# A change to a kernel

A Trainium2 kernel in raw Bass. Each change is traced through the code before it is run; then its result is given, and at the end why.

## The inputs

From the reference program:

~~~python
D_MODEL = 1024
BATCH = 1
SEQ = 256
DEPTH = 2
N_EVEN = (DEPTH + 1) // 2
N_ODD = DEPTH // 2
RMS_EPS = 1e-6
DA_HEADS = 4
DA_HEAD_DIM = 64
DA_V_DIM = 2 * DA_HEAD_DIM
DA_QK_WIDTH = 2 * DA_HEADS * DA_HEAD_DIM
DA_V_WIDTH = DA_HEADS * DA_V_DIM
Q_BLOCK = 128
ROPE_THETA = 500000.0
ROT_DIM = DA_HEAD_DIM // 4
SUBLN_EPS = 1e-5
SC_WIDTH = 512
SC_GROUPS = 8
SC_KERNEL = 3
EVEN_IN_WIDTH = 2 * DA_QK_WIDTH + DA_V_WIDTH + 3 * SC_WIDTH
EVEN_MIX_WIDTH = DA_V_WIDTH + SC_WIDTH
DN_HEADS = 8
DN_HEAD_DIM = 128
DN_WIDTH = DN_HEADS * DN_HEAD_DIM
DN_CONV = 4
DN_CHUNK = 64
ODD_IN_WIDTH = 4 * DN_WIDTH + 2 * DN_HEADS
D_FF = 3584
N_EXPERTS = 8
TOP_K = 2
EXPERT_D_FF = 3584
MOE_BLOCK = 256
PLE_DIM = 256
kernel_name = "hybrid_diffattn_shortconv_gdn_moe_trunk"
~~~

The reference program's inputs, by name, type and shape:

~~~text
x: float32 [1, 256, 1024]
p: float32 [2, 1, 256, 256]
positions: int32 [1, 256]
ln_mix: float32 [2, 1024]
ln_ffn: float32 [2, 1024]
ln_ple: float32 [2, 1024]
ln_final: float32 [1024]
w_in_even: float32 [1, 1024, 3072]
w_out_even: float32 [1, 1024, 1024]
lam_q1: float32 [1, 64]
lam_k1: float32 [1, 64]
lam_q2: float32 [1, 64]
lam_k2: float32 [1, 64]
subln_gain: float32 [1, 128]
conv_w_short: float32 [1, 3, 512]
w_in_odd: float32 [1, 1024, 4112]
conv_w_qkv: float32 [1, 4, 3072]
a_log: float32 [1, 8]
dt_bias: float32 [1, 8]
onorm_gain: float32 [1, 128]
w_out_odd: float32 [1, 1024, 1024]
w1_dense: float32 [1, 1024, 3584]
w3_dense: float32 [1, 1024, 3584]
w2_dense: float32 [1, 3584, 1024]
w_router: float32 [1, 1024, 8]
w1_moe: float32 [1, 8, 1024, 3584]
w3_moe: float32 [1, 8, 1024, 3584]
w2_moe: float32 [1, 8, 3584, 1024]
w_ple_gate: float32 [2, 1024, 1024]
w_ple_proj: float32 [2, 256, 1024]
~~~

## The kernel

This version passes the check below. Parts that the changes do not touch are left out, as marked.

~~~python
import math
from contextlib import ExitStack
import numpy as np
import concourse.bass as bass
from concourse import mybir
F32 = mybir.dt.float32
F32R = mybir.dt.float32r
I32 = mybir.dt.int32
ALU = mybir.AluOpType
ACT = mybir.ActivationFunctionType
AX = mybir.AxisListType.X
P = 128
SEQ = 256
D = 1024
NT = SEQ // P
KC = D // P
# ... lines 17 to 29 left out
FF = 3584
FJ = FF // 512
NE = 8
MAX_OVER = 3
HALF_FJ = 2 * FJ
PIECE = 2048
# ... lines 36 to 41 stand in the diff
ROWS_IN = 16 * 7
SMALL_IN = 16 * 11
LEVELS = 7
C_ID, C_UP, C_ONE, C_IOTA, C_LEV = 0, 128, 256, 384, 512
# ... lines 46 to 53 left out
P_PROJ_E = P_MLP + 3 * HALF_FJ
P_GATE_E = P_PROJ_E + 2
P_QKV_O = P_GATE_E + 4
P_Z = P_QKV_O + 12
# ... lines 58 to 64 stand in the diff
    c[:, C_ID:C_ID + P] = np.eye(P)
    c[:, C_UP:C_UP + P] = i[:, None] <= i[None, :]
    c[:, C_ONE:C_ONE + P] = 1.0
# ... lines 68 to 78 left out
def up_down_order(steps):
    order = [(0, 0), (1, 0)]
    for j in range(1, steps):
        order += [(0, j), (1, j), (2, j - 1)]
# ... lines 83 to 89 stand in the diff
    with ctx:
        def sb(name, shape, dt=F32):
            return ctx.enter_context(nc.sbuf_tensor(name, shape, dt))
        def sem(name):
            return ctx.enter_context(nc.semaphore(name))
        raw = sb("raw", [P, RAW, PIECE])
        w_hi = sb("w_hi", [P, SPLIT, PIECE], F32R)
        w_lo = sb("w_lo", [P, SPLIT, PIECE], F32R)
        with ExitStack() as place:
            x_hi, x_lo = (place.enter_context(nc.sbuf_tensor(x, [P, KC * SEQ], F32R)) for x in ("x_hi", "x_lo"))
        second_hi = sb("second_hi", [P, KC * SEQ])
        second_lo = sb("second_lo", [P, KC * SEQ])
        h = sb("h", [P, NT, D])
        hn = sb("hn", [P, NT, D])
# ... lines 104 to 140 left out
        bec = sb("bec", [P, NT, HEADS_D])
        ealog = sb("ealog", [P, HEADS_D])
        l2n = yneg[:, :, :].rearrange("p t (q n) -> p t q n", q=2).rearrange("p t q n -> p q t n")
# ... lines 144 to 153 stand in the diff
        xs_hi, xs_lo = by_chunk(x_hi), by_chunk(x_lo)
        ident = con[:, C_ID:C_ID + P]
        upper = con[:, C_UP:C_UP + P]
        ones = con[:, C_ONE:C_ONE + P]
        iota = con[:, C_IOTA:C_IOTA + P]
# ... lines 159 to 167 left out
            def take(self, *dims, dt=F32):
                self.n += 1
                size = int(np.prod(dims))
                v = self.held.enter_context(nc.sbuf_tensor(f"{self.name}{self.n}", [P, size], dt))[:, :]
                if len(dims) == 1:
                    return v
                names = "abcd"[:len(dims)]
                return v.rearrange(f"p ({' '.join(names)}) -> p {' '.join(names)}",
                                   **dict(zip(names[1:], dims[1:])))
            def close(self):
                self.held.close()
        G_MIX, G_FFN, G_PLE, G_SUB, G_ON, G_CW = 0, 16, 32, 48, 49, 50
        GAIN_AT = [G_MIX, G_FFN, G_PLE, G_MIX + KC, G_FFN + KC, G_PLE + KC]
        ar = Area("even")
# ... lines 182 to 203 left out
        ar = Area("ff")
        sil = ar.take(2, 512)
        gated = ar.take(2, 512)
        g_hi = ar.take(2, 512, dt=F32R)
        g_lo = ar.take(2, 512, dt=F32R)
        sgm = hn
        ptmp = ar.take(2, 512)
        p_tok = ar.take(NT, PLE)
        p_hi = ar.take(2, SEQ, dt=F32R)
# ... lines 213 to 226 stand in the diff
        r_eq = ar.take(NT, NE * NE)
        r_rank = ar.take(NT, NE)
# ... lines 229 to 236 left out
        r_ov = ar.take(NE)
        r_w = ar.take(NE * NE)
        r_ord = ar.take(NE)
# ... lines 240 to 245 stand in the diff
        PADW = DN_TAPS - 1 + SEQ
        upo_flat = ar.take(2 * 4 * PADW)
        upo = upo_flat.rearrange("p (a b c) -> p a b c", a=2, b=4)
        def and_in(first, x, at, names, **dims):
            return first, x[:, at:at + HEADS_D * P].rearrange(names, **dims)
        LT = and_in(ar.take(HEADS_D, P), second_hi, 0, "p (h s) -> p h s", h=HEADS_D)
        X = and_in(ar.take(HEADS_D, P), second_hi, 1024, "p (h s) -> p h s", h=HEADS_D)
# ... lines 253 to 260 left out
        ktok = upo_flat[:, 0:NT * D].rearrange("p (t h d) -> p t h d", **by_tok)
# ... lines 262 to 268 left out
        raw_in = [sem(f"raw_in{i}") for i in range(RAW)]
        hi_rdy, lo_rdy = sem("hi_rdy"), sem("lo_rdy")
        piece_used = sem("piece_used")
# ... lines 272 to 310 left out
        m_sel, m_xg_ps, m_xhi, m_xlo, m_sT_ps, m_sT = (sem(x) for x in (
            "m_sel", "m_xg_ps", "m_xhi", "m_xlo", "m_sT_ps", "m_sT"))
        m_silu, m_gated, m_gTps, m_ghi, m_glo, m_ysb, m_sc, m_add = (sem(x) for x in (
            "m_silu", "m_gated", "m_gTps", "m_ghi", "m_glo", "m_ysb", "m_sc", "m_add"))
        gffn_in, m_hn, m_hhi, m_hlo, m_y0, m_yhi = (sem(x) for x in ("gffn_in", "m_hn", "m_hhi", "m_hlo", "m_y0", "m_yhi"))
        f_out = sem("f_out")
# ... lines 317 to 322 stand in the diff
            return w.rearrange("(k p) n -> p k n", p=P)[:, :, j * SEQ:(j + 1) * SEQ]
        def part_rows(w, j):
            return w.rearrange("(k p) n -> p k n", p=P)[:, 2 * j:2 * j + 2, :]
        def split_of(n, width):
            return tuple(w[:, n % SPLIT, :].rearrange("p (k n) -> p k n", n=width) for w in (w_hi, w_lo))
# ... lines 328 to 344 left out
        def _(sp):
            def put(n, src):
                dst = raw[:, n % RAW, 0:src.shape[1] * src.shape[2]].rearrange("p (k n) -> p k n", n=src.shape[2])
                sp.dma_start(dst, src).then_inc(raw_in[n % RAW], 16)
# ... lines 349 to 369 left out
            assert 16 * len(rows) == ROWS_IN
            sp.dma_start(h[:, 0, :], x_v[:, 0, :]).then_inc(x_in[0], 16)
            sp.dma_start(h[:, 1, :], x_v[:, 1, :]).then_inc(x_in[1], 16)
            sp.dma_start(con[:, 0:P], a["con"][:, 0:P]).then_inc(id_in, 16)
            for dst, src in rows:
                sp.dma_start(dst, src).then_inc(rows_in, 16)
            for n, src in enumerate(static):
                if n == 3:
                    for dst, at in small:
                        sp.dma_start(dst, at, allow_slow_non_contiguous=True).then_inc(small_in, 16)
                if n >= RAW:
# ... lines 381 to 387 stand in the diff
                    w = w[:, :, 4 * part:4 * part + 4, j * 512:(j + 1) * 512]
# ... lines 389 to 406 stand in the diff
                sp.wait_ge(f_out, t + 1)
                sp.dma_start(out_v[:, t, :], hn[:, t, :]).then_inc(out_done, 16)
            sp.wait_ge(out_done, 16 * NT)
        @block.tensor
        def _(pe):
            def split_wait(n):
                pe.wait_ge(lo_rdy, n + 1)
# ... lines 414 to 421 left out
            def tokens_out(banks, x, n, half, tiles=NT, norm=None):
                wh, wl = split_of(n, 512)
                for t in range(tiles):
                    for k in range(4):
                        if t == 0:
                            first(norm, 4 * half + k)
                        xk = tuple(v[:, 4 * half + k, t * P:(t + 1) * P] for v in x)
                        last = product(ps[:, banks[t], :], xk, (wh[:, k, :], wl[:, k, :]),
                                       half == 0 and k == 0, half == 1 and k == 3)
                last.then_inc(piece_used, 1)
            def channels_out(bank, n, norm=None):
                wh, wl = split_of(n, SEQ)
# ... lines 434 to 440 left out
                last.then_inc(piece_used, 1)
# ... lines 442 to 445 left out
            def turn(bank, src, done):
                for c in range(4):
                    last = pe.transpose(ps[:, bank, c * P:(c + 1) * P], src[:, c * P:(c + 1) * P], ident)
                last.then_inc(done, 1)
            def norm_x(n):
                for t in range(NT):
                    pe.wait_ge(n_hn, NT * n + t + 1)
                    for k in range(KC):
                        at = (k % 2) * SEQ + t * P
# ... lines 455 to 460 left out
            pe.transpose(ps[:, 4, 128:224], rows2[0:96, :], ident[0:96, 0:96]).then_inc(st_ps, 1)
# ... lines 462 to 471 left out
            for b in range(4):
                for c in (2 * b, 2 * b + 1):
                    for t in range(NT):
                        at = (c % 2) * SEQ + t * P
# ... lines 476 to 496 left out
            for hd in range(HEADS_A):
# ... lines 498 to 500 left out
                for kt in range(NT):
                    for t in range(NT):
                        at = kt * SEQ + t * P
# ... lines 504 to 519 left out
            for b in range(2):
                for hd in (2 * b, 2 * b + 1):
                    for t in range(NT):
                        at = (hd % 2) * SEQ + t * P
# ... lines 524 to 541 left out
            for s in range(HALF_FJ):
# ... lines 543 to 550 left out
                wh, wl = split_of(n, D)
                for c in range(2):
                    for t in range(NT):
                        at = c * SEQ + t * P
                        for half in range(2):
                            cut = slice(half * 512, (half + 1) * 512)
# ... lines 557 to 561 left out
            def embed(i, wait_piece, wait_h=None):
                pe.wait_ge(pT_lo, i + 1)
                for c in range(2):
                    wait_piece(c)
                    wh, wl = (w[:, (P_PROJ_E * (1 - i) + c) % SPLIT, 0:D] for w in (w_hi, w_lo))
                    for j in range(2):
                        if c == 0 and j == 1 and wait_h is not None:
                            wait_h()
                        cut = slice(j * 512, (j + 1) * 512)
                        for t in range(NT):
                            tok = slice(t * P, (t + 1) * P)
                            last = product(ps[:, 2 * j + t, :], (p_hi[:, c, tok], p_lo[:, c, tok]),
                                           (wh[:, cut], wl[:, cut]), c == 0, c == 1)
                    last.then_inc(piece_used, 1)
                norm_x(2 + 3 * i)
                pe.wait_ge(n_lo, KC * (2 + 3 * i) + 2)
                for j in range(2):
                    for half in range(2):
                        wait_piece(2 + 2 * j + half)
                        tokens_out((4 + 2 * j, 5 + 2 * j), (xs_hi, xs_lo), P_GATE_E * (1 - i) + 2 * i + 2 * j + half,
                                   half, norm=2 + 3 * i if j == 0 else None)
# ... lines 583 to 585 left out
            def small_product(norm, bank, width, wh, wl, done):
                for t in range(NT):
                    for k in range(KC):
                        if t == 0:
                            first(norm, k)
                        tok = slice(t * P, (t + 1) * P)
# ... lines 592 to 595 left out
            def l2_sum(g):
                pe.wait_ge(l2_sq, g + 1)
                squares = bt[0][:, g % 2].rearrange("p a b -> p (a b)")
                for c in range(2):
                    for t in range(NT):
                        at = t * 8 + (2 * g + c) % 8
# ... lines 602 to 653 left out
            for t in range(NT):
                tok = slice(t * P, (t + 1) * P)
# ... lines 656 to 659 left out
                for g in range(2):
# ... lines 661 to 668 left out
                    for c in range(4):
                        last = pe.matmul(head_cols(2 + g, c), beta[:, t, 4 * g + c:4 * g + c + 1].broadcast_to([P, P]),
                                         ident, start=True, stop=True)
# ... lines 672 to 767 left out
            for t in range(NT):
                pe.wait_ge(od_nrm, t + 1)
                for hd in range(HEADS_D):
                    at = (hd % 2) * SEQ + t * P
                    last = pe.transpose(ps[:, hd // 2, at:at + P], AT[:, t, hd, :], ident)
# ... lines 773 to 781 left out
            pe.matmul(ps[:, 5, NE:2 * NE], ones, r_m[:, 0, :], start=True, stop=False)
            pe.matmul(ps[:, 5, NE:2 * NE], upper, r_m[:, 1, :], start=False, stop=True)
# ... lines 784 to 801 stand in the diff
                        pe.matmul(ps[:, 2 + 4 * t + half, :], selT[:, tok], y_hi[:, cut], start=True, stop=False)
                        pe.matmul(ps[:, 2 + 4 * t + half, :], selT[:, tok], y_lo[:, cut],
                                  start=False, stop=True).then_inc(m_sc, 1)
            pe.wait_ge(m_hlo, NT)
# ... lines 806 to 845 stand in the diff
                            for c in range(2):
# ... lines 847 to 863 stand in the diff
            def link(ins):
                count[0] += 1
                ins.then_inc(act_link, 1)
                act.wait_ge(act_link, count[0])
            def split(n, used, landed):
                act.wait_ge(raw_in[n % RAW], landed)
                if used is not None:
                    act.wait_ge(piece_used, used)
                act.activation(w_hi[:, n % SPLIT, :], raw[:, n % RAW, :], ACT.Copy).then_inc(hi_rdy, 1)
            ahead = [0]
            def splits(upto):
                while ahead[0] <= upto:
                    n = ahead[0]
                    if n in (P_PROJ_E, P_PROJ_E + 1):
                        act.wait_ge(raw_in[n % RAW], 16 * (n // RAW + 1))
                        act.wait_ge(piece_used, n - SPLIT + 1)
                        act.activation(w_hi[:, n % SPLIT, 0:D], raw[:, n % RAW, 0:D], ACT.Copy).then_inc(hi_rdy, 1)
# ... lines 881 to 885 left out
            def norm_std(n, h_wait):
                load_table(ACT.Sqrt)
                for t in range(NT):
                    h_wait(t)
                    link(act.activation(hn[:, t, :], h[:, t, :], ACT.Square, accum_out=ssq[:, n, t:t + 1]))
                    act.activation(std[:, n, t:t + 1], ssq[:, n, t:t + 1], ACT.Sqrt, scale=1.0 / D,
                                   bias=eps6[:, 0:1]).then_inc(n_std, 1)
            def h_is(n):
                return lambda t: act.wait_ge(h_ready, H_AT[n][t])
            def norm_hi(n):
                for k in range(KC):
                    act.wait_ge(n_ps, 4 * n + k // 2 + 1)
                    act.activation(xs_hi[:, k, :], ps[:, N_BANK[n] + k // 2, (k % 2) * SEQ:(k % 2 + 1) * SEQ], ACT.Copy,
                                   scale=gT[:, GAIN_AT[n] + k:GAIN_AT[n] + k + 1]).then_inc(n_hi, 1)
            act.wait_ge(eps_set, 1)
            norm_std(0, lambda t: act.wait_ge(x_in[t], 16))
# ... lines 902 to 909 left out
            for n in range(2):
                splits(P_QKV_E + 2 * n + 3)
                act.wait_ge(piece_used, P_QKV_E + 2 * n + 2)
                for t in range(NT):
                    act.activation(qk[:, t, n * 512:(n + 1) * 512], ps[:, 4 + 2 * n + t, :], ACT.Copy).then_inc(qkv_sb, 1)
            splits(P_QKV_E + 7)
            act.wait_ge(piece_used, P_QKV_E + 6)
            for t in range(NT):
                act.activation(vt[:, t, :], ps[:, t, :], ACT.Copy).then_inc(v_sb, 1)
            act.wait_ge(small_in, SMALL_IN)
            act.activation(wba_hi[:, :, :], wba[:, :, :], ACT.Copy).then_inc(small_hi, 1)
# ... lines 921 to 975 left out
            def embed(i, pieces, used):
                norm_hi(2 + 3 * i)
                for j in range(2):
                    pieces(5 + 2 * j)
                    load_table(ACT.Sigmoid)
                    used(2 * j + 4)
                    for t in range(NT):
                        act.activation(sgm[:, t, j * 512:(j + 1) * 512], ps[:, 4 + 2 * j + t, :], ACT.Sigmoid).then_inc(sgm_sb, 1)
# ... lines 984 to 1062 left out
            for t in range(NT):
                for g in range(2):
                    act.wait_ge(x1_ps, 2 * t + g + 1)
                    act.activation(X[t][:, 4 * g:4 * g + 4, :], out_of(2 * t + g), ACT.Copy).then_inc(x1_sb, 1)
            for l in range(1, LEVELS):
                for t in range(NT):
                    for g in range(2):
                        act.wait_ge(p_ps, at_level(l, t, g))
                        act.activation(pm[t][:, g], out_of(2 * t + g), ACT.Copy).then_inc(p_sb, 1)
            for g in range(2):
                act.wait_ge(u_ps, g + 1)
                act.activation(un[0][:, 4 * g:4 * g + 4, :], out_of(g), ACT.Copy).then_inc(u_sb, 1)
            for g in range(2):
                act.wait_ge(w_ps, g + 1)
                act.activation(nwT[:, 4 * g:4 * g + 4, :], out_of(6 + g), ACT.Copy, scale=-1.0).then_inc(w_sb, 1)
            for g in range(2):
                act.wait_ge(s_ps, g + 1)
                act.activation(S1[:, 4 * g:4 * g + 4, :], out_of(4 + g), ACT.Copy).then_inc(s_sb, 1)
# ... lines 1081 to 1085 left out
            for g in range(2):
                act.wait_ge(u_ps, 2 + g + 1)
                act.activation(un[1][:, 4 * g:4 * g + 4, :], out_of(6 + g), ACT.Copy).then_inc(u_sb, 1)
# ... lines 1089 to 1092 left out
            for b in range(4):
                act.wait_ge(odT_ps, b + 1)
                act.activation(xs_hi[:, 2 * b:2 * b + 2, :], ps[:, b, :].rearrange("p (c s) -> p c s", c=2), ACT.Copy,
                               scale=gT[:, G_ON:G_ON + 1]).then_inc(odT_hi, 1)
            splits(P_OUT_O + 5)
            norm_std(4, h_is(4))
            splits(P_MOE + 2)
            act.dma_start(p_tok[:, :, :], a["p"][1, 0].rearrange("(t p) d -> p t d", p=P)).then_inc(p_in, 16)
            act.dma_start(gfin[:, :], a["ln_final"].unsqueeze(0).broadcast_to([P, D])).then_inc(gfin_in, 16)
            act.dma_start(gffn[:, :], a["ln_ffn"][1:2, :].broadcast_to([P, D])).then_inc(gffn_in, 16)
            norm_hi(4)
            for t in range(NT):
                act.wait_ge(m_hn, t + 1)
                act.activation(hn_hi[:, t, :], hn[:, t, :], ACT.Copy).then_inc(m_hhi, 1)
            act.wait_ge(lg_max, 1)
            for t in range(NT):
# ... lines 1109 to 1169 stand in the diff
            for l in range(LEVELS):
                for t in range(NT):
                    for g in range(2):
# ... lines 1173 to 1183 left out
        def _(dve):
            count = [0]
            def link(ins):
                count[0] += 1
                ins.then_inc(dve_link, 1)
                dve.wait_ge(dve_link, count[0])
            def split(n, hi_count, width=PIECE):
                dve.wait_ge(hi_rdy, hi_count)
                dve.tensor_tensor(w_lo[:, n % SPLIT, 0:width], raw[:, n % RAW, 0:width],
                                  w_hi[:, n % SPLIT, 0:width].bitcast(F32), ALU.subtract).then_inc(lo_rdy, 1)
# ... lines 1194 to 1207 left out
            def norm_lo(n):
                for k in range(KC):
                    dve.wait_ge(n_hi, KC * n + 2 * (k // 2) + 2)
                    dve.scalar_tensor_tensor(xs_lo[:, k, :], ps[:, N_BANK[n] + k // 2, (k % 2) * SEQ:(k % 2 + 1) * SEQ],
                                             gT[:, GAIN_AT[n] + k:GAIN_AT[n] + k + 1], xs_hi[:, k, :].bitcast(F32),
                                             ALU.mult, ALU.subtract).then_inc(n_lo, 1)
# ... lines 1214 to 1376 left out
            def embed(i, pieces, used):
                norm_lo(2 + 3 * i)
                pieces(5)
                for j in range(2):
                    for t in range(NT):
                        dve.wait_ge(sgm_sb, 4 * i + 2 * j + t + 1)
                        link(dve.tensor_tensor(ptmp[:, t, :], sgm[:, t, j * 512:(j + 1) * 512],
                                               ps[:, 2 * j + t, :], ALU.mult))
                        add_h(t, j, ptmp[:, t, :]).then_inc(h_ready, 1)
                    if j == 0:
                        pieces(7)
# ... lines 1388 to 1477 left out
            for t in range(NT):
# ... lines 1479 to 1488 left out
                for g in range(2):
                    dve.wait_ge(bt_rdy, u + g + 1)
                    dve.tensor_tensor(XT[:, t, 4 * g:4 * g + 4, :], over(ident, 4), bt[t][:, g], ALU.subtract).then_inc(x1_rdy, 1)
            dve.wait_ge(k_sb, 4)
            for l in range(1, LEVELS):
                for t in range(NT):
                    if l == LEVELS - 1:
                        dve.wait_ge(p_ps, at_level(l, t, 1))
                        scale = dcy[:, 0, 1, :] if t == 0 else bec[:, 1, :]
                        dve.tensor_tensor(kbe[t], ktok[:, t], along(scale, P), ALU.mult).then_inc(ksc_rdy, 1)
                    for g in range(2):
# ... lines 1500 to 1508 left out
                        dve.tensor_tensor(XT[:, t, heads, :], XT[:, t, heads, :], out_of(6 + g),
                                          ALU.subtract).then_inc(x_sb, 1)
# ... lines 1511 to 1524 left out
            for b in range(4):
                dve.wait_ge(odT_hi, b + 1)
                dve.scalar_tensor_tensor(xs_lo[:, 2 * b:2 * b + 2, :], ps[:, b, :].rearrange("p (c s) -> p c s", c=2),
                                         gT[:, G_ON:G_ON + 1], xs_hi[:, 2 * b:2 * b + 2, :].bitcast(F32),
                                         ALU.mult, ALU.subtract).then_inc(odT_lo, 1)
            link(dve.memset(zero, 0.0))
            dve.tensor_copy(y_hi, zero.broadcast_to([P, D]))
            dve.tensor_copy(selT, zero.broadcast_to([P, SEQ]))
            dve.tensor_copy(y_lo, zero.broadcast_to([P, D])).then_inc(m_ysb, 2)
            for j in range(2):
                splits(P_OUT_O + 2 * j + 3)
                dve.wait_ge(piece_used, P_OUT_O + 2 * j + 2)
# ... lines 1537 to 1551 stand in the diff
            norm_lo(4)
            dve.wait_ge(gffn_in, 16)
            for t in range(NT):
                dve.tensor_tensor(hn[:, t, :], hn[:, t, :], gffn, ALU.mult).then_inc(m_hn, 1)
            for t in range(NT):
                dve.wait_ge(m_hhi, t + 1)
                dve.tensor_tensor(hn_lo[:, t, :], hn[:, t, :], hn_hi[:, t, :].bitcast(F32), ALU.subtract).then_inc(m_hlo, 1)
            dve.wait_ge(lg_ps, 1)
            link(dve.tensor_copy(r_l, ps[:, 4, 0:NT * NE].rearrange("p (t e) -> p t e", t=NT)))
            link(dve.tensor_reduce(r_mx, r_l, AX, ALU.max))
            dve.tensor_scalar(r_nmx, r_mx, -1.0, None, ALU.mult).then_inc(lg_max, 1)
            for t in range(NT):
                other, own = over(r_l[:, t, :], NE), along(r_l[:, t, :], NE)
                dve.tensor_tensor(r_gt[:, t, :].rearrange("p (e f) -> p e f", e=NE), other, own, ALU.is_gt)
                last = dve.tensor_tensor(r_eq[:, t, :].rearrange("p (e f) -> p e f", e=NE), other, own, ALU.is_equal)
# ... lines 1567 to 1586 left out
            link(dve.tensor_tensor(w3, con[:, C_LOW:C_LOW + NE * NE].rearrange("p (e f) -> p e f", e=NE),
                                   over(r_ov, NE), ALU.mult))
            link(dve.tensor_reduce(r_ord, w3, AX, ALU.add))
            for i in range(MAX_OVER):
                last = dve.tensor_scalar(r_sl[:, i, :], r_ord, float(i), None, ALU.is_equal)
            link(last)
            link(dve.tensor_tensor(r_sl, r_sl, over(r_ov, MAX_OVER), ALU.mult))
            for t in range(NT):
                last = dve.tensor_tensor(r_t[:, t], r_sl, over(r_im[:, t, :], MAX_OVER), ALU.mult)
            link(last)
            link(dve.tensor_reduce(posb[:, :, NE:NE + MAX_OVER], r_t, AX, ALU.add))
            link(dve.tensor_scalar(posb[:, :, NE:NE + MAX_OVER], posb[:, :, NE:NE + MAX_OVER], -1.0 - P, None, ALU.add))
            for t in range(NT):
                last = dve.tensor_tensor(r_t[:, t], r_sl, over(gateb[:, t, 0:NE], MAX_OVER), ALU.mult)
            link(last)
            link(dve.tensor_reduce(gateb[:, :, NE:NE + MAX_OVER], r_t, AX, ALU.add))
            tokens_lo(0)
# ... lines 1604 to 1662 stand in the diff
                link(dve.reciprocal(rstd[:, 6, t:t + 1], std[:, 6, t:t + 1]))
                dve.scalar_tensor_tensor(hn[:, t, :], h[:, t, :], rstd[:, 6, t:t + 1], gfin, ALU.mult, ALU.mult).then_inc(f_out, 1)
# ... lines 1665 to 1681 left out
~~~

## The check

Each version is built for the chip and then run in the instruction-level simulator with its race detector on. The run must end, and the outputs must be finite and agree with the reference within bounds. A version can fail by a data race, a semaphore race, a deadlock, NaN or inf, wrong values, a read of memory that it has not written, or a refusal by the build. The simulator fills memory that was never written with NaN and refuses most reads of bytes that still belong to an earlier tile. The race detector takes semaphore waits and drains, with what follows from them, as order. Queue order serves between TensorE's matmuls and transposes, except in the row-tile case below; on another engine it does not order a compute instruction's write after an earlier compute instruction's read, whatever the distance. It also counts as data races, when nothing orders them, two engines on one PSUM bank and 32-partition quadrant, reads included; two matmuls from different row tiles of one tiling mode into one bank and quadrant; and two Pool instructions in which different Q7 cores both read or both write the same 16 partitions, the cores being counted from each operand's start partition. A wait on an engine's compute instruction covers its earlier compute instructions. Most reads of SBUF or PSUM bytes last written under another tensor's name are refused, padding included.

## Change 1, to the kernel above

~~~diff
--- before.py
+++ after.py
@@ -36,6 +36,8 @@
 RAW = 6
 SPLIT = 3
 PER_BLOCK = 6 * FJ
+STEPS = 2 * FJ
+PER_PAIR = 2 * PER_BLOCK
 PLE = 256
 NEG = -1.0e30
 TWO_PI = (6.28125, 0.0019350051879882812, 2 * math.pi - 6.28125 - 0.0019350051879882812)
@@ -58,7 +60,7 @@
 P_OUT_O = P_Z + 4
 P_MOE = P_OUT_O + 4
 for ring in (RAW, SPLIT):
-    assert P_MOE % ring == 0 and PER_BLOCK % ring == 0
+    assert P_MOE % ring == 0 and PER_PAIR % ring == 0
 def shape_constants():
     c = np.zeros((P, C_W), np.float32)
     i = np.arange(P)
@@ -83,7 +85,7 @@
     return order + [(2, steps - 1)]
 MLP_ORDER = up_down_order(HALF_FJ)
 MLP_AT = {key: P_MLP + i for i, key in enumerate(MLP_ORDER)}
-MOE_ORDER = [(m, j, part) for m, j in up_down_order(FJ) for part in range(2)]
+MOE_ORDER = [(m, s, part) for m, s in up_down_order(STEPS) for part in range(2)]
 MOE_AT = {key: i for i, key in enumerate(MOE_ORDER)}
 def trunk(nc, a, out):
     ctx = ExitStack()
@@ -144,10 +146,7 @@
         l2f = ba[:, :, :].rearrange("p t (q n) -> p t q n", q=2).rearrange("p t q n -> p q t n")
         zero = eps5[:, 2:3]
         table = eps5[:, 1:2]
-        NBC = NE + MAX_OVER + 1
-        posb = sb("posb", [P, NT, NBC])
-        gateb = sb("gateb", [P, NT, NBC])
-        blk_i = sb("blk_i", [P, 16], I32)
+        NBC = NE + MAX_OVER + 3
         ps = ctx.enter_context(nc.psum_tensor("ps", [P, 8, 512], F32))
         def by_chunk(x, n=SEQ):
             return x[:, 0:KC * n].rearrange("p (k s) -> p k s", k=KC)
@@ -213,14 +212,14 @@
         p_lo = ar.take(2, SEQ, dt=F32R)
         gfin = ar.take(D)
         gffn = ar.take(D)
-        xg_hi, xg_lo = by_chunk(x_hi, P), by_chunk(x_lo, P)
+        xg_hi, xg_lo = xs_hi, xs_lo
         hn_hi = ar.take(NT, D, dt=F32R)
         hn_lo = ar.take(NT, D, dt=F32R)
         y_hi = ar.take(D, dt=F32R)
         y_lo = ar.take(D, dt=F32R)
-        sel = ar.take(NT, P, dt=F32R)
+        sel = ar.take(NT, 2 * P, dt=F32R)
         selT = ar.take(SEQ, dt=F32R)
-        gsel = ar.take(NT)
+        gsel = ar.take(2, NT)
         gslot = ar.take(1)
         r_l = ar.take(NT, NE)
         r_gt = ar.take(NT, NE * NE)
@@ -240,6 +239,9 @@
         r_sl = ar.take(MAX_OVER, NE)
         r_t = ar.take(NT, MAX_OVER, NE)
         blk_f = ar.take(16)
+        posb = ar.take(NT, NBC)
+        gateb = ar.take(NT, NBC)
+        blk_i = ar.take(16, dt=I32)
         ar.close()
         ar = Area("odd")
         qkvT = ar.take(QKV_CHUNKS, SEQ)
@@ -317,6 +319,7 @@
         H_AT = {1: (3, 4), 2: (6, 8), 3: (11, 12), 4: (15, 16), 6: (19, 20)}
         H_MOE = (3, 4)
         N_BANK = (0, 4, 4, 4, 0, 4)
+        G_BANK = (0, 1, 6, 7)
         def part_k(w, j, half):
             return w.rearrange("(k p) n -> p k n", p=P)[:, 4 * half:4 * half + 4, j * 512:(j + 1) * 512]
         def part_n(w, j):
@@ -381,7 +384,8 @@
                     sp.wait_ge(lo_rdy, n - RAW + 1)
                 put(n, src)
             def expert_piece(e, i):
-                m, j, part = MOE_ORDER[i]
+                m, s, part = MOE_ORDER[i]
+                j = s % FJ
                 w = a[("w1_moe", "w3_moe", "w2_moe")[m]].rearrange("o e (k p) n -> p (o e) k n", p=P)
                 w = w[:, bass.ds(e, 1)]
                 if m < 2:
@@ -389,18 +393,18 @@
                 else:
                     w = w[:, :, 4 * j + 2 * part:4 * j + 2 * part + 2, :]
                 return w.rearrange("p o k n -> p (o k) n")
-            for i in range(PER_BLOCK):
+            for i in range(PER_PAIR):
                 sp.wait_ge(lo_rdy, P_MOE + i - RAW + 1)
-                put(i, expert_piece(0, i))
+                put(i, expert_piece(MOE_ORDER[i][1] // FJ, i))
             sp.wait_ge(tab_rdy, 1)
-            nblk = sp.value_load(blk_i[0:1, 15:16], min_val=NE, max_val=NE + MAX_OVER)
-            with sp.Fori(1, nblk) as b:
-                e = sp.value_load(blk_i[0:1, bass.ds(b, 1)], min_val=0, max_val=NE - 1)
-                for i in range(PER_BLOCK):
-                    sp.wait_ge(lo_rdy, b * PER_BLOCK + (P_MOE + i - RAW + 1))
-                    put(i, expert_piece(e, i))
+            npair = sp.value_load(blk_i[0:1, 15:16], min_val=NE // 2, max_val=(NE + MAX_OVER + 1) // 2)
+            with sp.Fori(1, npair) as b:
+                e = [sp.value_load(blk_i[0:1, bass.ds(2 * b + u, 1)], min_val=0, max_val=NE - 1) for u in range(2)]
+                for i in range(PER_PAIR):
+                    sp.wait_ge(lo_rdy, b * PER_PAIR + (P_MOE + i - RAW + 1))
+                    put(i, expert_piece(e[MOE_ORDER[i][1] // FJ], i))
             for i, src in enumerate(proj_w[1] + gate_w[1]):
-                sp.wait_ge(lo_rdy, nblk * PER_BLOCK + (P_MOE + i - RAW + 1))
+                sp.wait_ge(lo_rdy, npair * PER_PAIR + (P_MOE + i - RAW + 1))
                 put(i, src)
             out_v = out.rearrange("o (t p) d -> p (o t) d", p=P)
             for t in range(NT):
@@ -784,18 +788,18 @@
             pe.matmul(ps[:, 5, 2 * NE:3 * NE], ones, r_m[:, 0, :], start=True, stop=False)
             pe.matmul(ps[:, 5, 2 * NE:3 * NE], ones, r_m[:, 1, :], start=False, stop=True).then_inc(rk_ps, 1)
             def gather():
-                for q in range(2):
-                    for c in range(4):
+                for q, bank in enumerate(G_BANK):
+                    for c in range(2):
                         for t in range(NT):
-                            tok = slice((4 * q + c) * P, (4 * q + c + 1) * P)
-                            pe.matmul(ps[:, 6 + q, c * P:(c + 1) * P], hn_hi[:, t, tok], sel[:, t, :],
+                            chunk = slice((2 * q + c) * P, (2 * q + c + 1) * P)
+                            pe.matmul(ps[:, bank, c * SEQ:(c + 1) * SEQ], hn_hi[:, t, chunk], sel[:, t, :],
                                       start=(t == 0), stop=False)
-                            last = pe.matmul(ps[:, 6 + q, c * P:(c + 1) * P], hn_lo[:, t, tok], sel[:, t, :],
+                            last = pe.matmul(ps[:, bank, c * SEQ:(c + 1) * SEQ], hn_lo[:, t, chunk], sel[:, t, :],
                                              start=False, stop=(t == NT - 1))
                     last.then_inc(m_xg_ps, 1)
-            def scatter(b):
+            def scatter(done):
                 for half in range(2):
-                    pe.wait_ge(m_ysb, b * 2 + (half + 1))
+                    pe.wait_ge(m_ysb, done + (half + 1))
                     cut = slice(half * 512, (half + 1) * 512)
                     for t in range(NT):
                         tok = slice(t * P, (t + 1) * P)
@@ -806,40 +810,27 @@
             pe.wait_ge(m_sel, 1)
             gather()
             pe.wait_ge(tab_rdy, 1)
-            nblk = pe.value_load(blk_i[0:1, 15:16], min_val=NE, max_val=NE + MAX_OVER)
-            with pe.Fori(0, nblk) as b:
+            npair = pe.value_load(blk_i[0:1, 15:16], min_val=NE // 2, max_val=(NE + MAX_OVER + 1) // 2)
+            with pe.Fori(0, npair) as b:
                 def ready(i):
-                    pe.wait_ge(lo_rdy, b * PER_BLOCK + (P_MOE + i + 1))
-                def up(m, j):
+                    pe.wait_ge(lo_rdy, b * PER_PAIR + (P_MOE + i + 1))
+                def up(m, s):
+                    u = s // FJ
+                    x = tuple(v[:, :, u * P:(u + 1) * P] for v in (xg_hi, xg_lo))
                     for half in range(2):
-                        i = MOE_AT[m, j, half]
+                        i = MOE_AT[m, s, half]
                         ready(i)
-                        tokens_out((2 * (j % 2) + m,), (xg_hi, xg_lo), i, half, 1)
-                pe.wait_ge(m_xlo, b * 2 + 2)
-                up(0, 0)
-                scatter(b)
-                up(1, 0)
-                pe.wait_ge(m_add, b * 4 + 4)
-                for t in range(NT):
-                    pe.transpose(ps[:, 6, t * P:(t + 1) * P], sel[:, t, :].bitcast(F32), ident)
-                for t in range(NT):
-                    last = pe.matmul(ps[:, 6, SEQ:SEQ + 1], sel[:, t, :].bitcast(F32), gsel[:, t:t + 1],
-                                     start=(t == 0), stop=(t == NT - 1))
-                last.then_inc(m_sT_ps, 1)
-                for j in range(FJ):
-                    if j + 1 < FJ:
-                        up(0, j + 1)
-                    pe.wait_ge(m_gated, b * FJ + (j + 1))
-                    turn(2 * (j % 2), gated[:, j % 2, :], m_gTps)
-                    if j + 1 < FJ:
-                        up(1, j + 1)
-                    else:
-                        pe.wait_ge(m_sel, b + 2)
-                        pe.wait_ge(m_sT, b + 1)
-                        gather()
-                    pe.wait_ge(m_glo, b * FJ + (j + 1))
+                        tokens_out((2 * (s % 2) + m,), x, i, half, 1)
+                def slots_out(u):
+                    for t in range(NT):
+                        pe.transpose(ps[:, 6, t * P:(t + 1) * P], sel[:, t, u * P:(u + 1) * P].bitcast(F32), ident)
+                    for t in range(NT):
+                        last = pe.matmul(ps[:, 6, SEQ:SEQ + 1], sel[:, t, u * P:(u + 1) * P].bitcast(F32),
+                                         gsel[:, u, t:t + 1], start=(t == 0), stop=(t == NT - 1))
+                    last.then_inc(m_sT_ps, 1)
+                def down(s):
                     for part in range(2):
-                        i = MOE_AT[2, j, part]
+                        i = MOE_AT[2, s, part]
                         ready(i)
                         wh, wl = split_of(i, D)
                         for half in range(2):
@@ -847,17 +838,41 @@
                                 at = (2 * part + c) * P
                                 cut = slice(half * 512, (half + 1) * 512)
                                 last = product(ps[:, 4 + half, :],
-                                               (g_hi[:, j % 2, at:at + P], g_lo[:, j % 2, at:at + P]),
-                                               (wh[:, c, cut], wl[:, c, cut]),
-                                               j == 0 and part == 0 and c == 0, j == FJ - 1 and part == 1 and c == 1)
-                            if j == FJ - 1 and part == 1 and half == 0:
+                                               (g_hi[:, s % 2, at:at + P], g_lo[:, s % 2, at:at + P]),
+                                               (wh[:, c, cut], wl[:, c, cut]), s % FJ == 0 and part == 0 and c == 0,
+                                               s % FJ == FJ - 1 and part == 1 and c == 1)
+                            if s % FJ == FJ - 1 and part == 1 and half == 0:
                                 last.then_inc(m_y0, 1)
                         last.then_inc(piece_used, 1)
-            pe.wait_ge(m_xlo, nblk * 2 + 2)
+                pe.wait_ge(m_xlo, b * 4 + 4)
+                up(0, 0)
+                scatter(b * 4)
+                up(1, 0)
+                pe.wait_ge(m_add, b * 8 + 4)
+                slots_out(0)
+                for s in range(STEPS):
+                    if s + 1 < STEPS:
+                        up(0, s + 1)
+                    pe.wait_ge(m_gated, b * STEPS + (s + 1))
+                    turn(2 * (s % 2), gated[:, s % 2, :], m_gTps)
+                    if s + 1 < STEPS:
+                        up(1, s + 1)
+                    else:
+                        pe.wait_ge(m_sel, b + 2)
+                        pe.wait_ge(m_sT, b * 2 + 2)
+                        gather()
+                    pe.wait_ge(m_glo, b * STEPS + (s + 1))
+                    if s == FJ:
+                        scatter(b * 4 + 2)
+                    down(s)
+                    if s == FJ:
+                        pe.wait_ge(m_add, b * 8 + 8)
+                        slots_out(1)
+            pe.wait_ge(m_xlo, npair * 4 + 4)
             turn_p(1)
-            scatter(nblk)
-            embed(1, lambda i: pe.wait_ge(lo_rdy, nblk * PER_BLOCK + (P_MOE + i + 1)),
-                  lambda: pe.wait_ge(m_add, nblk * 4 + H_MOE[1]))
+            scatter(npair * 4)
+            embed(1, lambda i: pe.wait_ge(lo_rdy, npair * PER_PAIR + (P_MOE + i + 1)),
+                  lambda: pe.wait_ge(m_add, npair * 8 + H_MOE[1]))
         @block.scalar
         def _(act):
             count = [0]
@@ -1109,61 +1124,72 @@
                 last = act.activation(r_e[:, t, :], r_l[:, t, :], ACT.Exp, bias=r_nmx[:, t:t + 1])
             last.then_inc(lg_exp, 1)
             def tokens_hi(done):
-                for q in range(2):
+                for q, bank in enumerate(G_BANK):
                     act.wait_ge(m_xg_ps, done + (q + 1))
-                    act.activation(xg_hi[:, 4 * q:4 * q + 4, :], ps[:, 6 + q, :].rearrange("p (c s) -> p c s", c=4),
+                    act.activation(xg_hi[:, 2 * q:2 * q + 2, :], ps[:, bank, :].rearrange("p (c s) -> p c s", c=2),
                                    ACT.Copy).then_inc(m_xhi, 1)
             tokens_hi(0)
             act.wait_ge(tab_rdy, 1)
-            nblk = act.value_load(blk_i[0:1, 15:16], min_val=NE, max_val=NE + MAX_OVER)
-            with act.Fori(0, nblk) as b:
+            npair = act.value_load(blk_i[0:1, 15:16], min_val=NE // 2, max_val=(NE + MAX_OVER + 1) // 2)
+            with act.Fori(0, npair) as b:
                 at = [SPLIT]
                 def pieces(upto):
                     while at[0] <= upto:
                         i = at[0]
-                        split(i, b * PER_BLOCK + (P_MOE + i - SPLIT + 1),
-                              b * (16 * PER_BLOCK // RAW) + 16 * ((P_MOE + i) // RAW + 1))
+                        split(i, b * PER_PAIR + (P_MOE + i - SPLIT + 1),
+                              b * (16 * PER_PAIR // RAW) + 16 * ((P_MOE + i) // RAW + 1))
                         at[0] += 1
-                def silu_of(j):
-                    i = MOE_AT[0, j, 1]
+                def silu_of(s):
+                    i = MOE_AT[0, s, 1]
                     pieces(i + 2)
-                    act.wait_ge(piece_used, b * PER_BLOCK + (P_MOE + i + 1))
-                    act.activation(sil[:, j % 2, :], ps[:, 2 * (j % 2), :], ACT.Silu).then_inc(m_silu, 1)
+                    act.wait_ge(piece_used, b * PER_PAIR + (P_MOE + i + 1))
+                    act.activation(sil[:, s % 2, :], ps[:, 2 * (s % 2), :], ACT.Silu).then_inc(m_silu, 1)
+                def slots_in(u):
+                    act.wait_ge(m_sT_ps, b * 2 + (u + 1))
+                    act.activation(gslot, ps[:, 6, SEQ:SEQ + 1], ACT.Copy)
+                    act.activation(selT, ps[:, 6, 0:SEQ], ACT.Copy).then_inc(m_sT, 1)
+                def y_first(u):
+                    i = MOE_AT[2, u * FJ + FJ - 1, 1]
+                    act.wait_ge(m_sT, b * 2 + (u + 1))
+                    for half in range(2):
+                        if half == 0:
+                            act.wait_ge(m_y0, b * 2 + (u + 1))
+                        else:
+                            act.wait_ge(piece_used, b * PER_PAIR + (P_MOE + i + 1))
+                        act.activation(y_hi[:, half * 512:(half + 1) * 512], ps[:, 4 + half, :], ACT.Copy,
+                                       scale=gslot[:, 0:1]).then_inc(m_yhi, 1)
                 silu_of(0)
                 pieces(MOE_AT[1, 0, 1] + 2)
-                act.wait_ge(m_sT_ps, b + 1)
-                act.activation(gslot, ps[:, 6, SEQ:SEQ + 1], ACT.Copy)
-                act.activation(selT, ps[:, 6, 0:SEQ], ACT.Copy).then_inc(m_sT, 1)
-                for j in range(FJ):
-                    if j + 1 < FJ:
-                        silu_of(j + 1)
+                slots_in(0)
+                for s in range(STEPS):
+                    if s == FJ:
+                        pieces(MOE_AT[2, s - 1, 1] + 2)
+                        y_first(0)
+                    if s == FJ + 1:
+                        pieces(MOE_AT[2, s - 1, 1] + 2)
+                        slots_in(1)
+                    if s + 1 < STEPS:
+                        silu_of(s + 1)
                     else:
-                        pieces(MOE_AT[2, j - 1, 1] + 2)
-                    act.wait_ge(m_gTps, b * FJ + (j + 1))
-                    act.activation(g_hi[:, j % 2, :], ps[:, 2 * (j % 2), :], ACT.Copy).then_inc(m_ghi, 1)
-                tokens_hi(b * 2 + 2)
-                pieces(PER_BLOCK + 1)
-                act.wait_ge(m_sT, b + 1)
-                for half in range(2):
-                    if half == 0:
-                        act.wait_ge(m_y0, b + 1)
-                    else:
-                        act.wait_ge(piece_used, b * PER_BLOCK + (P_MOE + PER_BLOCK))
-                    act.activation(y_hi[:, half * 512:(half + 1) * 512], ps[:, 4 + half, :], ACT.Copy,
-                                   scale=gslot[:, 0:1]).then_inc(m_yhi, 1)
-                pieces(PER_BLOCK + 2)
+                        pieces(MOE_AT[2, s - 1, 1] + 2)
+                    act.wait_ge(m_gTps, b * STEPS + (s + 1))
+                    act.activation(g_hi[:, s % 2, :], ps[:, 2 * (s % 2), :], ACT.Copy).then_inc(m_ghi, 1)
+                tokens_hi(b * 4 + 4)
+                pieces(PER_PAIR + 1)
+                y_first(1)
+                pieces(PER_PAIR + 2)
             p_first(1)
-            norm_std(5, lambda t: act.wait_ge(m_add, nblk * 4 + H_MOE[t]))
+            norm_std(5, lambda t: act.wait_ge(m_add, npair * 8 + H_MOE[t]))
             tail = [SPLIT]
             def tail_pieces(upto):
                 while tail[0] <= min(upto, 5):
                     i = tail[0]
                     width = D if i < 2 else PIECE
-                    act.wait_ge(raw_in[i % RAW], nblk * (16 * PER_BLOCK // RAW) + 16 * ((P_MOE + i) // RAW + 1))
-                    act.wait_ge(piece_used, nblk * PER_BLOCK + (P_MOE + i - SPLIT + 1))
+                    act.wait_ge(raw_in[i % RAW], npair * (16 * PER_PAIR // RAW) + 16 * ((P_MOE + i) // RAW + 1))
+                    act.wait_ge(piece_used, npair * PER_PAIR + (P_MOE + i - SPLIT + 1))
                     act.activation(w_hi[:, i % SPLIT, 0:width], raw[:, i % RAW, 0:width], ACT.Copy).then_inc(hi_rdy, 1)
                     tail[0] += 1
-            embed(1, tail_pieces, lambda i: act.wait_ge(piece_used, nblk * PER_BLOCK + (P_MOE + i)))
+            embed(1, tail_pieces, lambda i: act.wait_ge(piece_used, npair * PER_PAIR + (P_MOE + i)))
             norm_std(6, h_is(6))
         @block.gpsimd
         def _(pool):
@@ -1537,15 +1563,17 @@
                 for t in range(NT):
                     add_h(t, j, ps[:, 4 + 2 * j + t, :]).then_inc(h_ready, 1)
             def select(b):
-                for t in range(NT):
-                    dve.tensor_scalar(sel[:, t, :], iota, posb[:, t, bass.ds(b, 1)], None, ALU.is_equal)
-                    last = dve.tensor_copy(gsel[:, t:t + 1], gateb[:, t, bass.ds(b, 1)])
+                for u in range(2):
+                    for t in range(NT):
+                        dve.tensor_scalar(sel[:, t, u * P:(u + 1) * P], iota, posb[:, t, bass.ds(2 * b + u, 1)], None,
+                                          ALU.is_equal)
+                        last = dve.tensor_copy(gsel[:, u, t:t + 1], gateb[:, t, bass.ds(2 * b + u, 1)])
                 last.then_inc(m_sel, 1)
             def tokens_lo(done):
-                for q in range(2):
+                for q, bank in enumerate(G_BANK):
                     dve.wait_ge(m_xhi, done + (q + 1))
-                    dve.tensor_tensor(xg_lo[:, 4 * q:4 * q + 4, :], ps[:, 6 + q, :].rearrange("p (c s) -> p c s", c=4),
-                                      xg_hi[:, 4 * q:4 * q + 4, :].bitcast(F32), ALU.subtract).then_inc(m_xlo, 1)
+                    dve.tensor_tensor(xg_lo[:, 2 * q:2 * q + 2, :], ps[:, bank, :].rearrange("p (c s) -> p c s", c=2),
+                                      xg_hi[:, 2 * q:2 * q + 2, :].bitcast(F32), ALU.subtract).then_inc(m_xlo, 1)
             dve.wait_ge(h_ready, H_AT[4][1])
             norm_hn(4)
             splits(P_MOE + 2)
@@ -1604,59 +1632,69 @@
             link(dve.tensor_tensor(r_sl, r_sl, over(con[:, C_EID:C_EID + NE], MAX_OVER), ALU.mult))
             dve.tensor_reduce(blk_f[:, NE:NE + MAX_OVER], r_sl, AX, ALU.add)
             dve.tensor_copy(blk_f[:, 0:NE], con[:, C_EID:C_EID + NE])
-            link(dve.tensor_reduce(blk_f[:, 15:16], r_ov, AX, ALU.add))
-            link(dve.tensor_scalar(blk_f[:, 15:16], blk_f[:, 15:16], float(NE), None, ALU.add))
+            link(dve.tensor_reduce(blk_f[:, 14:15], r_ov, AX, ALU.add))
+            link(dve.tensor_scalar(blk_f[:, 15:16], blk_f[:, 14:15], 0.5, float(NE // 2), ALU.is_gt, ALU.add))
+            link(dve.tensor_scalar(blk_f[:, 14:15], blk_f[:, 14:15], 2.5, None, ALU.is_gt))
+            link(dve.tensor_tensor(blk_f[:, 15:16], blk_f[:, 15:16], blk_f[:, 14:15], ALU.add))
             dve.tensor_copy(blk_i[:, :], blk_f).then_inc(tab_rdy, 1)
             dve.wait_ge(tab_rdy, 1)
-            nblk = dve.value_load(blk_i[0:1, 15:16], min_val=NE, max_val=NE + MAX_OVER)
-            def adds(b):
+            npair = dve.value_load(blk_i[0:1, 15:16], min_val=NE // 2, max_val=(NE + MAX_OVER + 1) // 2)
+            def adds(done):
                 for half in range(2):
                     for t in range(NT):
-                        dve.wait_ge(m_sc, b * 4 + (2 * half + t + 1))
+                        dve.wait_ge(m_sc, done + (2 * half + t + 1))
                         add_h(t, half, ps[:, 2 + 4 * t + half, :]).then_inc(m_add, 1)
-            with dve.Fori(0, nblk) as b:
+            with dve.Fori(0, npair) as b:
                 at = [SPLIT]
                 def pieces(upto):
                     while at[0] <= upto:
-                        split(at[0], b * PER_BLOCK + (P_MOE + at[0] + 1))
+                        split(at[0], b * PER_PAIR + (P_MOE + at[0] + 1))
                         at[0] += 1
+                def y_second(u):
+                    for half in range(2):
+                        cut = slice(half * 512, (half + 1) * 512)
+                        dve.wait_ge(m_yhi, b * 4 + (2 * u + half + 1))
+                        dve.scalar_tensor_tensor(y_lo[:, cut], ps[:, 4 + half, :], gslot[:, 0:1],
+                                                 y_hi[:, cut].bitcast(F32), ALU.mult, ALU.subtract).then_inc(m_ysb, 1)
                 pieces(3)
-                adds(b)
-                for j in range(FJ):
-                    i = MOE_AT[1, j, 1]
+                adds(b * 8)
+                for s in range(STEPS):
+                    i = MOE_AT[1, s, 1]
                     pieces(i + 2)
-                    dve.wait_ge(piece_used, b * PER_BLOCK + (P_MOE + i + 1))
-                    dve.wait_ge(m_silu, b * FJ + (j + 1))
-                    dve.tensor_tensor(gated[:, j % 2, :], sil[:, j % 2, :], ps[:, 2 * (j % 2) + 1, :],
+                    dve.wait_ge(piece_used, b * PER_PAIR + (P_MOE + i + 1))
+                    dve.wait_ge(m_silu, b * STEPS + (s + 1))
+                    dve.tensor_tensor(gated[:, s % 2, :], sil[:, s % 2, :], ps[:, 2 * (s % 2) + 1, :],
                                       ALU.mult).then_inc(m_gated, 1)
-                    if j == 0:
-                        dve.wait_ge(m_sT_ps, b + 1)
+                    if s == FJ:
+                        pieces(MOE_AT[2, s - 1, 1] + 2)
+                        y_second(0)
+                    if s == FJ + 2:
+                        dve.wait_ge(m_sT_ps, b * 2 + 2)
                         select(b + 1)
-                    if j + 1 < FJ:
-                        pieces(MOE_AT[0, j + 1, 1] + 2)
+                    if s + 1 < STEPS:
+                        pieces(MOE_AT[0, s + 1, 1] + 2)
                     else:
-                        pieces(MOE_AT[2, j - 1, 1] + 2)
-                    dve.wait_ge(m_ghi, b * FJ + (j + 1))
-                    dve.tensor_tensor(g_lo[:, j % 2, :], ps[:, 2 * (j % 2), :], g_hi[:, j % 2, :].bitcast(F32),
+                        pieces(MOE_AT[2, s - 1, 1] + 2)
+                    dve.wait_ge(m_ghi, b * STEPS + (s + 1))
+                    dve.tensor_tensor(g_lo[:, s % 2, :], ps[:, 2 * (s % 2), :], g_hi[:, s % 2, :].bitcast(F32),
                                       ALU.subtract).then_inc(m_glo, 1)
-                tokens_lo(b * 2 + 2)
-                pieces(PER_BLOCK + 1)
-                for half in range(2):
-                    cut = slice(half * 512, (half + 1) * 512)
-                    dve.wait_ge(m_yhi, b * 2 + (half + 1))
-                    dve.scalar_tensor_tensor(y_lo[:, cut], ps[:, 4 + half, :], gslot[:, 0:1], y_hi[:, cut].bitcast(F32),
-                                             ALU.mult, ALU.subtract).then_inc(m_ysb, 1)
-                pieces(PER_BLOCK + 2)
+                    if s == FJ:
+                        pieces(MOE_AT[2, s, 1])
+                        adds(b * 8 + 4)
+                tokens_lo(b * 4 + 4)
+                pieces(PER_PAIR + 1)
+                y_second(1)
+                pieces(PER_PAIR + 2)
             p_second(1)
-            adds(nblk)
-            dve.wait_ge(m_add, nblk * 4 + H_MOE[1])
+            adds(npair * 8)
+            dve.wait_ge(m_add, npair * 8 + H_MOE[1])
             norm_hn(5)
             tail = [SPLIT]
             def tail_pieces(upto):
                 while tail[0] <= min(upto, 5):
-                    split(tail[0], nblk * PER_BLOCK + (P_MOE + tail[0] + 1), D if tail[0] < 2 else PIECE)
+                    split(tail[0], npair * PER_PAIR + (P_MOE + tail[0] + 1), D if tail[0] < 2 else PIECE)
                     tail[0] += 1
-            embed(1, tail_pieces, lambda i: dve.wait_ge(piece_used, nblk * PER_BLOCK + (P_MOE + i)))
+            embed(1, tail_pieces, lambda i: dve.wait_ge(piece_used, npair * PER_PAIR + (P_MOE + i)))
             dve.wait_ge(gfin_in, 16)
             for t in range(NT):
                 dve.wait_ge(n_std, 6 * NT + t + 1)
~~~

### Trace

1. Hunks in order.
   - `STEPS = 14` and `PER_PAIR = 84` are added, and the ring assert now uses `PER_PAIR`.
   - `MOE_ORDER` runs over `STEPS`.
   - `NBC` goes from 12 to 14; `posb`, `gateb`, `blk_i` move from `sb` into area "ff".
   - `xg_hi/xg_lo` become the full `xs_hi/xs_lo`; `sel` is 256 wide and `gsel` is `[2, NT]`.
   - `G_BANK = (0, 1, 6, 7)` is added.
   - SP: pieces are loaded per pair, with two expert ids.
   - PE: `gather` fills four banks; there are two scatters and two `slots_out` per trip, and `down(s)`.
   - ACT: `slots_in(u)` and `y_first(u)`, with `tokens_hi` over four banks.
   - DVE: `select` covers two blocks; `npair` arithmetic; `y_second(u)`; two `adds` per trip.

2. Piece order. `up_down_order(14)` gives 42 keys, times two parts is 84; 84 % 6 = 84 % 3 = 0. Indices: (0,0)=0,1; (1,0)=2,3; (0,s)=4+6(s-1); (1,s) is two later; (2,s)=8+6s for s<13, and (2,13)=82,83. PE runs up(0,0), up(1,0), then up(0,s+1), up(1,s+1), down(s), which is the same order, so `piece_used` and `lo_rdy` counts match. Raw landing adds 16*84/6 per pair, with 14 pieces per slot: consistent.

3. `npair`. `blk_f[:, 14:15]` holds the overflow count v; column 15 becomes (v>0.5)+4; column 14 becomes v>2.5; the sum is 4,5,5,6 for v=0..3. That equals ceil((8+v)/2), and max_val is (8+3+1)//2=6. Each step is in `link`, so same-engine read-after-write is waited for. Column 14 was not a result before, so nothing else loses it. `tab_rdy` rises on the copy.

4. Are the widened index reads written? SP reads `blk_i` at most at 2*5+1=11; `select(b + 1)` reads columns up to 13 of 14. For v=0 the final select reads 8 and 9, which the printed reduces write into `[NE:NE + MAX_OVER]`. For v≥1 columns 11 to 13 matter; whoever fills them is in left-out lines. Nor do the printed lines show an early fill that would strike the even area's bytes after the move. This stays open without a fault shown. The whole of `blk_i` is written by the copy from all of `blk_f`, whose padding fill is also unseen and was already required.

5. Does the area move race? Printed writes of `posb`, `gateb`, `blk_i` sit late in DVE's router section, after the waits for logits; ff is then the live area. Growth of ff is about 1.3 KiB, against 256 bytes taken off persistent space; the total cannot be formed.

6. Gather into banks 0 and 1. At the start PE waits `m_sel` 1, which follows DVE's `norm_lo(4)` reads and, through `m_hhi`, ACT's `norm_hi(4)` reads. In the loop gather stands at s=13, whose own banks are 2 and 3. Banks 0 and 1 belong to s=12: PE has waited `m_gated` 14, which DVE raises after g_lo(12), itself after `m_ghi`. Bank 6 was read by `slots_in(1)`, closed by `m_sT` at b*2+2; bank 7 by `adds`, closed by `m_add` at b*8+8. Two 256-column groups fit one bank, and each finishes before the next `start`.

7. Does writing the full `xs_hi` hit a live reader? ACT waits `m_xg_ps`, raised after every up(…,13) read on PE. Four increments per gather match `done + q + 1` with done = 4b+4. PE waits `m_xlo` b*4+4 before up(0,0), which also frees banks 0, 1, 6, 7. All 8x256 columns are written under the x names, so the aliasing `second_hi` supplies none of the bytes read.

8. Scatter counts. `m_ysb` starts at 2 and rises 4 per pair. scatter(4b) waits up to 4b+2; scatter(4b+2) waits 4b+3 and 4b+4, met by u=0; the closing scatter waits 4*npair+2. `m_sc` and `m_add` rise 8 per pair, matching `adds(b * 8)`, `adds(b * 8 + 4)` and `npair * 8`.

9. Middle trip s=7 by hand. PE: up(0,8) to bank 0, turn(7) in bank 2, up(1,8) to bank 1, wait `m_glo` for step 8, then scatter into banks 2, 3, 6, 7. Bank 2 was last read by g_lo(7), bank 3 by gated(7): both are covered. Bank 6 was read by `slots_in(0)`, covered through `m_sT`, `m_yhi`, `m_ysb`. down(7) restarts banks 4 and 5 only after scatter waited both `m_ysb` halves, so `y_second(0)` has read them. up(0,9) into bank 2 follows `m_add` b*8+8.

10. Can s=7 and 8 deadlock? ACT pieces(47) needs piece 44 used: down(6), whose lo 44,45 DVE splits before gated(7). ACT y_first(0) needs `m_y0` and piece 45, both from down(6). DVE y_second(0) follows, then pieces(49); hi 49 needs 46 used, in up(0,8), whose lo 46,47 were already split. silu(8), g_hi(7), g_lo(7) proceed. down(7) needs lo 50,51; DVE splits exactly those with `pieces(MOE_AT[2, s, 1])` before `adds`, and hi 51 needs 48 used in up(1,8). ACT at s=8 runs pieces(53), needing 50 used, then waits `m_sT_ps`, which PE raises after down(7) and `m_add`. DVE's adds need only the scatter ahead of down(7). No cycle.

11. Shared small buffers. `gslot` and `selT` are rewritten in slots_in(1) after `m_sT_ps` 2b+2; that count follows `m_add`, which follows y_second(0) and, through `m_yhi`, ACT's own y_first(0). In slots_in(0) the same chain runs through the previous pair's y_second(1). `y_first(u)` waits `m_sT` 2b+u+1 for its own gslot write. `y_hi` overwrites follow `m_y0`, raised after the earlier scatter on PE.

12. `select(b + 1)` at s=9 waits `m_sT_ps` 2b+2, raised after PE's gather and both slots_out reads of sel and gsel. The gather at s=13 waits `m_sel` b+2. The initial select supplies the 1.

13. Last step s=13: PE does no up; its turn, gather and m_glo wait lead to down(13). ACT pieces(83) needs 80 used, done in down(12). tokens_hi precedes pieces(85), which needs 82 used in down(13); DVE has lo 83 beforehand. y_first(1) waits `m_y0` 2b+2 and piece 83 of the pair. The tail counts use npair consistently; banks of `turn_p` are left out, but PE has waited `m_xlo`.

14. Operand rules: scatter and gather still write 256- or 512-column fp32 PSUM outputs within a 2 KiB bank, within the Trainium skill's one-bank limit (PSUM page). The bitcast sel slice is 128 contiguous columns. The GpSimd engine gains no instruction.

15. Weighing. No fault is found in the printed lines. The riskiest new access is scatter(b*4+2) at s=7 beside y reads of banks 4 and 5 and that step's reads of banks 2 and 3; `pe.wait_ge(m_glo, b * STEPS + (s + 1))` and `pe.wait_ge(m_ysb, done + (half + 1))` close it. What remains is the hidden fill of the padded columns and the space total. The forecast is a pass.

Verdict before the run: it passes the check (chance of passing: 77 in 100).

### Result

The version passed the check. It also gave the right result on a Trainium2 chip.

## Why change 1 passed

A near version failed with a data race:

~~~text
PsumBankConflict: PSUM bank conflict (core 0): Activation READ(ps) and the earlier PE WRITE(ps) both use PSUM bank 2, partitions 0-31, and nothing orders them: the earlier instruction is PE instruction #5010 and engine Activation is only synchronized with PE instructions through #4991.
Prior Instruction I-6740 :  PE Matmult out=[dt.float32@ps_set+1024:[[4096, 128], [1, 256]]] in=[dt.float32r@ff15_set+256:[[512, 128], [1, 256]], dt.float32r@ff11_set+1536:[[2048, 128], [1, 128]]] start_tensor_calc=False stop_tensor_calc=False tile_size=(128, 128) tile_position=(0, 0) 
[cut]
~~~

From that version to this one:

~~~diff
--- before.py
+++ after.py
@@ -320,5 +320,5 @@
         H_MOE = (3, 4)
         N_BANK = (0, 4, 4, 4, 0, 4)
-        G_BANK = (6, 7, 2, 3)
+        G_BANK = (0, 1, 6, 7)
         def part_k(w, j, half):
             return w.rearrange("(k p) n -> p k n", p=P)[:, 4 * half:4 * half + 4, j * 512:(j + 1) * 512]
~~~

The easiest place to break is the gather at `s = 13`, which PE issues between `turn(2 * (s % 2), ...)` and the wait on `m_glo`. That step's own banks are 2 and 3: the turn has just filled bank 2, and ACT's `g_hi` copy and DVE's `g_lo` still have to read it.

`G_BANK = (0, 1, 6, 7)` keeps the gather off them. Banks 0 and 1 belong to step 12, and `pe.wait_ge(m_gated, b * STEPS + (s + 1))` covers their last reads: DVE raises that count after `g_lo(12)`, which itself waited `m_ghi`. `m_sT` and `m_add` cover banks 6 and 7.

The near version had `(6, 7, 2, 3)`. The write at `ps_set+1024` is bank 2, and the operand offsets 256 and 1536 give `t = 1`, chunk 4: the first half of `q = 2`. That matmul is the 19th of a gather (8 + 8 + 3), and 5010 − 4991 = 19, so ACT was ordered only up to the instruction just before the gather, likely the turn. The ACT read is not named; likely it is `act.activation(g_hi[:, s % 2, :], ps[:, 2 * (s % 2), :], ...)` at `s = 13`.

The deciding rule, from the check and the Trainium skill's PSUM page, is that two engines on one bank and quadrant need an order.

The trace in hindsight. The forecast was right. Step 6 decided it: it found the gather at `s = 13` standing beside banks 2 and 3 and closed banks 0, 1, 6 and 7 by their waits. Step 15 named another place, `scatter(b * 4 + 2)`, as riskiest, though the near run broke at the gather's bank choice. No step's conclusion proved false; the wording of step 9 slips, since the `m_glo` wait at `s = 7` is for count 8, which `g_lo(7)` raises, and not for `s = 8`. Step 4 left the fill of the columns beyond `NE + MAX_OVER` open, and step 5 the space total, both on left-out lines; the pass settles them for the input that was run, and the build shows that the space suffices. Overflow counts that this input does not produce are not run.

To carry over. When a prefetching gather is spread over more PSUM banks inside a software-pipelined loop, list for each new bank its last reader at that point of the last step, and find the wait that PE has already passed which covers that reader.
